# A change to a kernel

A Trainium2 kernel in raw Bass. Each change is traced through the code before it is run; then its result is given, and at the end why.

## The inputs

From the reference program:

~~~python
D_MODEL = 1024
BATCH = 1
SEQ = 1024
DEPTH = 1
DEC_BATCH = 8
DEC_SEQ = 1
PAST_LEN = 2048
PAGE_SIZE = 128
HEAD_DIM = 64
MIX_WIDTH = D_MODEL
N_HEADS_A = MIX_WIDTH // 2 // HEAD_DIM
N_HEADS_B = MIX_WIDTH // 2 // HEAD_DIM
N_KV_B = N_HEADS_B // 4
GQA_GROUP = N_HEADS_B // N_KV_B
A_PATTERNS = ((128, 1), (512, 4), (2048, 16))
A_WINDOW_MAX = 2048
B_WINDOW = 128
BLK = 128
D_FF = 2816
NUM_BUCKETS = 32
MAX_DISTANCE = 2048
N_HEADS_TOTAL = N_HEADS_A + N_HEADS_B
ALPHA = (2 * DEPTH) ** 0.25
BETA = (8 * DEPTH) ** -0.25
LN_EPS = 1e-5
NEG = -1e30
SCALE = HEAD_DIM ** -0.5
PROJ_COLS = 3 * N_HEADS_A * HEAD_DIM + N_HEADS_B * HEAD_DIM + 2 * N_KV_B * HEAD_DIM
kernel_name = "hymba_dilated_swa_sink_macaron_deepnorm_step"
~~~

The reference program's inputs, by name, type and shape:

~~~text
x_prompt: float32 [1, 1024, 1024]
x_sample: float32 [8, 1, 1024]
cache_a_k: float32 [1, 8, 2048, 8, 64]
cache_a_v: float32 [1, 8, 2048, 8, 64]
cache_b_k: float32 [1, 8, 128, 2, 64]
cache_b_v: float32 [1, 8, 128, 2, 64]
c_prompt: float32 [1, 1024]
c_sample: float32 [8, 1024]
rel_bias: float32 [32, 16]
w_ada: float32 [1, 1024, 9216]
b_ada: float32 [1, 9216]
ffn1_wg: float32 [1, 1024, 2816]
ffn1_wu: float32 [1, 1024, 2816]
ffn1_wd: float32 [1, 2816, 1024]
w_in: float32 [1, 1024, 2304]
w_out: float32 [1, 1024, 1024]
sinks: float32 [1, 8]
ffn2_wg: float32 [1, 1024, 2816]
ffn2_wu: float32 [1, 1024, 2816]
ffn2_wd: float32 [1, 2816, 1024]
ln_g: float32 [1, 3, 1024]
ln_b: float32 [1, 3, 1024]
~~~

## The kernel

This version passes the check below. Parts that the changes do not touch are left out, as marked.

~~~python
import math
from contextlib import ExitStack
import numpy as np
import concourse.bass as bass
from concourse import mybir
P = 128
D = 1024
KT = D // P
TP = 1024
NS = 8
T = TP + NS
TB = TP // P
NG = 3
# ... lines 14 to 16 left out
FT = FF // P
CH = FT // 2
HD = 64
NH = 8
PT = 18
TQA, TKA, TVA, TQB, TKB, TVB = 0, 4, 8, 12, 16, 17
MODS = 9
MT = MODS * KT
NC1 = 1 + NS
# ... lines 26 to 36 left out
        self.nc, self.base = nc, (nc.sbuf_base + 31) // 32 * 32
    def at(self, name, shape, dtype, offset):
        size = 4 * int(np.prod(shape[1:]))
        assert offset % 32 == 0 and self.base + offset + size <= self.nc.sbuf_usable_end, (name, offset, size)
        return self.nc.alloc_sbuf_tensor_at(name, shape, dtype, offset=self.base + offset)
# ... lines 42 to 60 left out
EXT = 3 * P
EXTA = TP + P
# ... lines 63 to 65 left out
    for kind, step in enumerate(STEPS_OF):
# ... lines 67 to 85 left out
def build(nc, io):
    ctx = ExitStack()
    with ctx:
        arena = Arena(nc)
        def sem(name):
            return ctx.enter_context(nc.semaphore(name))
        def dram(name, shape):
            return nc.dram_tensor(name, shape, F32, kind="Internal").ap()
        off = 0
        Y = arena.at("Y", [P, KT, T], F32, off); off += 4 * KT * T
        HOFF = off
# ... lines 97 to 101 left out
        def weight_slot(o):
            s = len(Whi)
            Whi.append(arena.at(f"Whi{s}", [P, KT, P], F32R, o))
            Wlo.append(arena.at(f"Wlo{s}", [P, KT, P], F32R, o + wbytes))
            return o + 2 * wbytes
        off = weight_slot(weight_slot(off))
        RAW = []
        for i in range(3):
            RAW.append(arena.at(f"RAW{i}", [P, KT, P], F32, off)); off += wbytes
        ident = arena.at("ident", [P, P], F32, off); off += 4 * P
        meanw = arena.at("meanw", [P, P], F32, off); off += 4 * P
        modT = arena.at("modT", [P, MT, NC1], F32, off); off += 4 * MT * NC1
# ... lines 114 to 121 stand in the diff
        yS = arena.at("yS", [P, KT, NS], F32, off); off += 4 * KT * NS
        yv = arena.at("yv", [P, 2, KT], F32, off); off += 4 * 2 * KT
        epst = arena.at("epst", [P, 8], F32, off); off += 32
        off = up32(off)
        BIG = off
        projT = arena.at("projT", [P, PT, T], F32, BIG)
        PROJ_END = BIG + up32(4 * PT * T)
        SIL, GF = [], []
        for i in range(2):
            SIL.append(arena.at(f"SIL{i}", [P, TG], F32, off)); off += up32(4 * TG)
# ... lines 132 to 137 stand in the diff
        for s in range(4):
            off = weight_slot(off)
        LNOFF = off
# ... lines 141 to 147 stand in the diff
            NT.append(arena.at(f"NT{i}", [P, KT, TG], F32, o)); o += 4 * KT * TG
        RSTD = []
        for g in range(NG):
            RSTD.append(arena.at(f"RSTD{g}", [P, TG], F32, o)); o += up32(4 * TG)
        SQ = arena.at("SQ", [P, KT, T], F32, HOFF + 4 * KT * T)
        XTOK = arena.at("XTOK", [P, TB, D], F32, HOFF)
# ... lines 154 to 159 stand in the diff
        bank = [psum[:, i, :] for i in range(8)]
        MISC = 7
        def group(g):
            return slice(g * TG, (g + 1) * TG)
        def mm3(pe, out, whi, wlo, xhi, xlo, first, last):
# ... lines 165 to 174 stand in the diff
        class Stream:
            def __init__(self, name):
                self.hi, self.ready = sem(name + "_w_hi"), sem(name + "_w_ready")
        class FFN:
            def __init__(self, n):
                self.n = n
                self.w = Stream(f"ffn{n}")
                self.up_done, self.down_done = sem(f"ffn{n}_up_done"), sem(f"ffn{n}_down_done")
                self.silu_done, self.gf_done = sem(f"ffn{n}_silu_done"), sem(f"ffn{n}_gf_done")
                self.g_hi, self.g_ready = sem(f"ffn{n}_g_hi"), sem(f"ffn{n}_g_ready")
                self.y_evac = sem(f"ffn{n}_y_evac")
# ... lines 186 to 194 left out
        ffn = {1: FFN(1), 2: FFN(2)}
# ... lines 196 to 204 left out
        ORDER = ["ffn1", "proj", "wout", "ffn2"]
        proj_done, proj_evac = sem("proj_done"), sem("proj_evac")
        wout_done, wout_evac = sem("wout_done"), sem("wout_evac")
        ln_mean, ln_centered, ln_squared, ln_var = (sem(x) for x in ("ln_mean", "ln_centered", "ln_squared", "ln_var"))
        ln_std, ln_rstd, ln_scaled, ln_hi = (sem(x) for x in ("ln_std", "ln_rstd", "ln_scaled", "ln_hi"))
        ln_lo, ln_y, ln_small = (sem(x) for x in ("ln_lo", "ln_y", "ln_small"))
        resid_done = sem("resid_done")
        class Norm:
            def __init__(self, i):
                self.i, self.norm, self.mod = i, i > 0, i < 3
            def at(self, g):
                return NG * self.i + g + 1
            def n_at(self, g):
                return NG * (self.i - 1) + g + 1
            def half_at(self, g, half):
                return 2 * (NG * self.i + g) + half + 1
        init = Norm(0)
# ... lines 222 to 228 left out
        def split_hi(act, phase, slot, raw, use):
            act.wait_ge(raw_in[raw], use * RAW_STEP[phase] + RAW_STEP[phase] + RAW_BEFORE[phase][raw])
            act.activation(Whi[slot][:, :, :], RAW[raw][:, :, :], ACT.Copy).then_inc(W[phase].hi, 1)
# ... lines 232 to 235 left out
        def after_phase(sp, phase):
            i = ORDER.index(phase)
            if i:
                before = ORDER[i - 1]
                ring = 3 if before.startswith("ffn") else 2
                sp.wait_ge(W[before].ready, PIECES[before] + ring)
        def ffn_fetch_chunk(sp, x, c, slots=range(6)):
            for s in slots:
                fetch(sp, f"ffn{x.n}", x.source(2 * c, s), 6 * c + s, s % 3, 2 * c + s // 3)
# ... lines 245 to 248 left out
                eng.wait_ge(x.down_done, UNIT_D * c + UNIT_D)
        def ffn_split_hi(act, x, c, s):
            ffn_slot_free(act, x, c, s)
# ... lines 252 to 259 stand in the diff
                    if g == 0:
                        pe.wait_ge(x.w.ready, 6 * c + 3 + 2 * (j + 1))
                    if j == 0:
                        pe.wait_ge(ln_lo, INPUT[f"ffn{x.n}"].half_at(g, 1))
                    pe.wait_ge(x.gf_done, 6 * c + u + 1)
                    for bk, s in ((gate, 2 * j), (up, 2 * j + 1)):
                        for k in range(KT):
# ... lines 267 to 274 stand in the diff
                for d in range(KT):
                    v = KT * g + d
                    bk = bank[4 + v % 3]
                    pe.wait_ge(x.y_evac, UNIT_D * c + v + 1)
                    for j in range(2):
# ... lines 280 to 287 stand in the diff
        def ffn_act(act, x, c, more):
            for u in range(6):
                act.wait_ge(x.up_done, 6 * c + u + 7)
# ... lines 291 to 294 left out
                act.activation(Ghi[u // 3][:, group(u % 3)], GF[u % 2][:, :], ACT.Copy).then_inc(x.g_hi, 1)
                if more and u == 2:
                    for s in (0, 1):
                        ffn_split_hi(act, x, c + 1, s)
# ... lines 299 to 305 stand in the diff
                dve.wait_ge(x.silu_done, 6 * c + u + 1)
# ... lines 307 to 316 stand in the diff
                    bk = bank[4 + v % 3]
                    n = TG if g < NG - 1 else PG
                    cols = slice(g * TG, g * TG + n)
                    dve.wait_ge(x.down_done, UNIT_D * c + v + UNIT_D + 1)
                    last = dve.scalar_tensor_tensor(Y[:, d, cols], bk[:, 0:n], G9[:, d, 0:1], Y[:, d, cols],
                                                    ALU.mult, ALU.add)
# ... lines 323 to 330 stand in the diff
            for u in range(6):
                j, g = u // 3, u % 3
                pool.wait_ge(x.g_hi, 6 * c + u + 1)
                pool.tensor_tensor(Glo[j][:, group(g)], GF[u % 2][:, :], Ghi[j][:, group(g)].bitcast(F32),
                                   ALU.subtract).then_inc(x.g_ready, 1)
                if more and u == 2:
                    for s in (0, 1):
                        ffn_split_lo(pool, x, c + 1, s)
# ... lines 339 to 378 stand in the diff
            o = MT + (3 * KT if what == "b" else 0) + i * KT
            return vecT[:, o:o + KT]
        prep_steps = [0]
        def prep(dve, shift, scale, norm, last_norm=False):
            def step(ins):
                prep_steps[0] += 1
                ins.then_inc(mod_prep, 1)
                dve.wait_ge(mod_prep, prep_steps[0])
            if scale is not None:
                step(dve.tensor_scalar(A9[:, :, :], mod(scale), 1.0, None, ALU.add))
            if norm is None:
                step(dve.tensor_copy(B9[:, :, :], mod(shift)))
                return
            g, b = lnv("g", norm), lnv("b", norm)
            if scale is not None:
                step(dve.tensor_tensor(B9[:, :, :], A9[:, :, :], b.unsqueeze(2).to_broadcast([P, KT, NC1]), ALU.mult))
                step(dve.tensor_tensor(B9[:, :, :], B9[:, :, :], mod(shift), ALU.add))
                step(dve.tensor_tensor(A9[:, :, :], A9[:, :, :], g.unsqueeze(2).to_broadcast([P, KT, NC1]), ALU.mult))
            a = 1.0 if last_norm else ALPHA
            step(dve.tensor_scalar(yv[:, 0, :], g, a, None, ALU.mult))
            step(dve.tensor_scalar(yv[:, 1, :], b, a, None, ALU.mult))
        def prep_gate(dve, which, factor):
            for ins in (lambda: dve.tensor_scalar(G9[:, :, :], mod(which), factor, None, ALU.mult),
                        lambda: dve.memset(yS[:, :, :], 0.0)):
                prep_steps[0] += 1
                ins().then_inc(mod_prep, 1)
                dve.wait_ge(mod_prep, prep_steps[0])
        def samples_in(dve):
            for ins in (lambda: dve.tensor_tensor(yS[:, :, :], yS[:, :, :], G9[:, :, 1:], ALU.mult),
                        lambda: dve.tensor_tensor(Y[:, :, TP:], Y[:, :, TP:], yS[:, :, :], ALU.add)):
                prep_steps[0] += 1
                ins().then_inc(mod_prep, 1)
# ... lines 411 to 415 left out
        def mean_pe(pe, n, g):
            sum_pe(pe, bank[MEAN_BANK[g]][:, 0:TG], lambda k: Y[:, k, group(g)]).then_inc(ln_mean, 1)
        def var_pe(pe, n, g):
            pe.wait_ge(ln_squared, n.n_at(g))
            sum_pe(pe, bank[VAR_BANK[g]][:, 0:TG], lambda k: SQ[:, k, group(g)]).then_inc(ln_var, 1)
# ... lines 421 to 435 left out
        def scaled(dve, n, g):
            def step(ins):
                small_steps[0] += 1
                ins.then_inc(ln_small, 1)
                dve.wait_ge(ln_small, small_steps[0])
            cols = PG if g == NG - 1 and n.mod else TG
            own = slice(g * TG, g * TG + cols)
            if n.norm:
                dve.wait_ge(ln_std, n.n_at(g))
                dve.reciprocal(RSTD[g][:, :], RSTD[g][:, :]).then_inc(ln_rstd, 1)
                dve.wait_ge(ln_rstd, n.n_at(g))
                dve.wait_ge(ln_centered, n.n_at(g))
            if n.mod and g == 2:
                dve.wait_ge(ln_lo, n.half_at(0, 1))
            if n.mod and g == NG - 1:
                ys, ts = Y[:, :, TP:], NT[g % 2][:, :, PG:]
                if n.norm:
                    step(dve.tensor_tensor(ts, ys, RSTD[g][:, PG:].unsqueeze(1).to_broadcast([P, KT, NS]), ALU.mult))
                    step(dve.tensor_tensor(ts, ts, A9[:, :, 1:], ALU.mult))
                else:
                    step(dve.tensor_tensor(ts, ys, A9[:, :, 1:], ALU.mult))
                step(dve.tensor_tensor(ts, ts, B9[:, :, 1:], ALU.add))
            if not n.norm:
                for k in range(KT):
                    last = dve.tensor_scalar(NT[g % 2][:, k, 0:cols], Y[:, k, own], A9[:, k, 0:1], B9[:, k, 0:1],
                                             ALU.mult, ALU.add)
                    if k % 4 == 3:
                        last.then_inc(ln_scaled, 1)
                return
            for k in range(KT):
                out = NT[g % 2][:, k, 0:cols] if n.mod else Y[:, k, own]
                gain = A9[:, k, 0:1] if n.mod else yv[:, 0, k:k + 1]
                last = dve.scalar_tensor_tensor(out, Y[:, k, own], gain, RSTD[g][:, 0:cols], ALU.mult, ALU.mult)
                if k % 4 == 3:
                    last.then_inc(ln_small if n.mod else ln_scaled, 1)
            if n.mod:
                for k in range(KT):
                    if k % 4 == 0:
                        small_steps[0] += 1
                        dve.wait_ge(ln_small, small_steps[0])
                    last = dve.tensor_scalar(NT[g % 2][:, k, 0:cols], NT[g % 2][:, k, 0:cols], B9[:, k, 0:1], None, ALU.add)
                    if k % 4 == 3:
                        last.then_inc(ln_scaled, 1)
# ... lines 479 to 487 left out
        def norm_y(dve, n, g):
            dve.wait_ge(ln_scaled, n.half_at(g, 1))
# ... lines 490 to 503 left out
        def square(act, n, g):
            act.wait_ge(ln_centered, n.n_at(g))
            act.activation(SQ[:, :, group(g)], Y[:, :, group(g)], ACT.Square).then_inc(ln_squared, 1)
        def std(act, n, g):
            act.wait_ge(ln_var, n.n_at(g))
            act.activation(RSTD[g][:, :], bank[VAR_BANK[g]][:, 0:TG], ACT.Sqrt, bias=epst[:, 0:1]).then_inc(ln_std, 1)
        def input_hi(act, n, g, half):
            ks = slice(4 * half, 4 * half + 4)
            act.wait_ge(ln_scaled, n.half_at(g, half))
            if n.mod:
                last = act.activation(Hhi[:, ks, group(g)], NT[g % 2][:, ks, :], ACT.Copy)
            else:
                for k in range(KT)[ks]:
                    y = Y[:, k, group(g)]
                    last = act.activation(y, y, ACT.Identity, bias=yv[:, 1, k:k + 1])
            last.then_inc(ln_hi, 1)
        def norm_act(act, n):
            if not n.norm:
# ... lines 522 to 527 stand in the diff
            std(act, n, 0)
            if n.i == 1:
# ... lines 530 to 538 left out
            if n.i == 3:
                out_half(act, 0, 1)
# ... lines 541 to 553 stand in the diff
                act.wait_ge(done, NG * (2 * i + j) - NG)
            split_hi(act, phase, j, j, i)
        def pair_pe(pe, phase, done, evac, i, h_numbers, h_sem):
            for j in range(2):
                pe.wait_ge(W[phase].ready, 2 * i + j + 3)
                for g in range(NG):
# ... lines 560 to 562 left out
                    for k in range(KT):
                        last = mm3(pe, bank[u][:, 0:TG], Whi[j][:, k, :], Wlo[j][:, k, :],
                                   Hhi[:, k, group(g)], Hlo[:, k, group(g)], k == 0, k == KT - 1)
                    last.then_inc(done, 1)
        def proj_fetch(sp, i):
            for j in range(2):
                sp.wait_ge(W["proj"].ready, 2 * i + j + 1)
                for k in (0, 4):
                    sp.dma_start(RAW[j][:, k:k + 4, :], win[:, k:k + 4, bass.ds((2 * i + j) * P, P)]).then_inc(raw_in[j], 16)
# ... lines 572 to 594 left out
        out_ready, out_pe, out_act = sem("out_ready"), sem("out_pe"), sem("out_act")
        out_slot = [sem(f"out_slot{i}") for i in range(4)]
        OUT_BANKS = ((3, 4), (0, 1))
        def wout_dve(dve, i):
            for j in range(2):
                for g in range(NG):
                    n = TG if g < NG - 1 else PG
                    d, cols = 2 * i + j, slice(g * TG, g * TG + n)
                    bk = bank[NG * j + g]
                    dve.wait_ge(wout_done, 6 * i + NG * j + g + 1)
                    last = dve.scalar_tensor_tensor(Y[:, d, cols], bk[:, 0:n], G9[:, d, 0:1], Y[:, d, cols],
                                                    ALU.mult, ALU.add)
                    if g == NG - 1:
                        last = dve.tensor_tensor(yS[:, d, :], yS[:, d, :], bk[:, PG:TG], ALU.add)
                    last.then_inc(wout_evac, 1)
        SCALE = HD ** -0.5
        bias_rows = dram("bias_rows", (P, NH * EXT))
# ... lines 612 to 622 stand in the diff
        VT = arena.at("VT", [P, TB, 10, HD], F32, o); o += 4 * TB * 10 * HD
        BIASA = arena.at("BIASA", [P, NH, TP], F32, o); o += 4 * NH * TP
# ... lines 625 to 628 left out
        assert o <= HOFF + 8 * KT * T
        o = MODROWOFF
# ... lines 631 to 646 left out
        kv_turned, kv_evac = sem("kv_turned"), sem("kv_evac")
        k_stored = [sem(f"k_stored{i}") for i in range(4)]
        v_stored = sem("v_stored")
        bb_in, ba_in, nsink_set = sem("bb_in"), sem("ba_in"), sem("nsink_set")
        s_done, s_read, exp_done = sem("s_done"), sem("s_read"), sem("exp_done")
        sink_sum, sink_exp, den_sum, rden_done, normed = (sem(x) for x in (
            "sink_sum", "sink_exp", "den_sum", "rden_done", "normed"))
        t_done, pv_done, o_evac_b, o_evac_a = sem("t_done"), sem("pv_done"), sem("o_evac_b"), sem("o_evac_a")
        t_evac = [sem("t_evac_act"), sem("t_evac_dve")]
        mix_split_hi, mix_split = sem("mix_split_hi"), sem("mix_split")
# ... lines 657 to 672 left out
        def scores_pe(pe, u, st):
# ... lines 674 to 688 left out
            else:
                t, first = u // TB - 1, 512 * st
# ... lines 691 to 696 left out
        def scores_dve(dve, u, st):
# ... lines 698 to 712 left out
            for e in range(2):
# ... lines 714 to 721 left out
                else:
                    first = 512 * st
# ... lines 724 to 730 left out
            if is_b(u) and st == 1:
                dve.wait_ge(s_read, 2 * m + 2)
                dve.tensor_tensor(U_SINK[:, u % 3, :], U_NEG[:, u % 3, :], sinkb[:, :], ALU.add).then_inc(sink_sum, 1)
# ... lines 734 to 752 left out
        def recip_dve(dve, u):
# ... lines 754 to 757 left out
            if is_b(u):
                dve.wait_ge(sink_exp, u + 1)
                dve.tensor_tensor(U_DEN[:, u % 3, :], U_DEN[:, u % 3, :], U_SINK[:, u % 3, :], ALU.add).then_inc(den_sum, 1)
# ... lines 761 to 911 left out
        def kv_sp(sp, b):
# ... lines 913 to 915 left out
            if b == TB - 1:
                sp.dma_start(io["bk_prompt"][0, 0].rearrange("t h d -> t (h d)"), KST[3][:, 512:640]).then_inc(out_stored, 16)
                sp.dma_start(io["bv_prompt"][0, 0], VT[:, b, NH:, 0:HD]).then_inc(out_stored, 16)
        def table_b_sp(sp):
            sp.wait_ge(bias_spread, 32)
            sp.dma_start(BIASB[:, :, :], bass.AP(bias_rows.tensor, P - 1, [[NH * EXT - 1, P], [EXT, NH], [1, 2 * P]])).then_inc(bb_in, 16)
            sp.dma_start(sinkb[:, :], bass.AP(io["sinks"].tensor, 0, [[0, P], [1, NH]])).then_inc(bb_in, 16)
        def table_a_sp(sp):
            sp.dma_start(BIASA[:, :, :], bass.AP(joint_rows.tensor, P - 1, [[NH * EXTA - 1, P], [EXTA, NH], [1, TP]])).then_inc(ba_in, 16)
# ... lines 925 to 955 left out
        samp_pe, samp_act, samp_dve = sem("samp_pe"), sem("samp_act"), sem("samp_dve")
        samp_done, new_out, new_in = (sem(x) for x in ("samp_done", "new_out", "new_in"))
        q_spread, q_copied, prd_own = sem("q_spread"), sem("q_copied"), sem("prd_own")
        samp_in = [sem(f"samp_in{i}") for i in range(3)]
        sampv_in = [sem(f"sampv_in{i}") for i in range(3)]
        BY_DVE = (2, 5)
        samp_tables = sem("samp_tables")
        prd_done, red_done, sampv_done = sem("prd_done"), sem("red_done"), sem("sampv_done")
# ... lines 964 to 980 left out
        def samp_outs_sp(sp):
            sp.wait_ge(samp_dve, samp_at["rows"])
            for name, t, w in (("ak_sample", TKA, 4), ("av_sample", TVA, 4), ("bk_sample", TKB, 1), ("bv_sample", TVB, 1)):
                sp.dma_start(io[name][0].rearrange("n t h d -> (n t) (h d)"), RS[:, t * P:(t + w) * P]).then_inc(out_stored, 16)
        def samp_tables_sp(sp):
            sp.wait_ge(kv_turned, TB)
            sp.wait_ge(bias_out, 80)
            sp.dma_start(who[:, :], io["const_who"]).then_inc(samp_tables, 16)
            sp.dma_start(SV1[:, SINK], bass.AP(io["sinks"].tensor, 0, [[0, NS], [1, NH], [1, 1]])).then_inc(samp_tables, 16)
            for k in range(4):
                sp.dma_start(SBIAS[:, k, :], bass.AP(bias_heads.tensor, k * NH * EXT + P - 1,
                                                     [[0, NS], [EXT, NH], [1, P + 1]])).then_inc(samp_tables, 16)
        def samp_new_sp(sp):
# ... lines 994 to 996 left out
            for a in range(2):
                sp.dma_start(SV1[:, 14 + a:15 + a], bass.AP(new_rows.tensor, a * ROWS, [[1, ROWS], [1, 1]])).then_inc(new_in, 16)
# ... lines 999 to 1016 left out
        def samp_sum_dve(dve, n):
# ... lines 1018 to 1024 left out
            dve.tensor_reduce(sT[:, 3, n, :], PRDB[n % 2][:, :, :], AXX, ALU.add).then_inc(red_done, 1)
# ... lines 1026 to 1070 left out
        def samp_dve_run(dve):
            def step(name, ins):
                ins.then_inc(samp_dve, 1)
# ... lines 1074 to 1097 left out
            step("bias", dve.tensor_tensor(SR[:, :, 0:P], bank[0][0:ROWS, :].rearrange("p (s k) -> p s k", s=4),
                                           SBIAS[:, :, 0:P], ALU.add))
# ... lines 1100 to 1138 left out
        def samp_act_run(act):
# ... lines 1140 to 1143 left out
            act.activation(SV1[:, EXPSINK], SV1[:, SINK], ACT.Exp, bias=SV1[:, 3:4]).then_inc(samp_act, 1)
        def out_half(eng, b, half):
# ... lines 1146 to 1151 left out
            out = dst[0:rows, half * 512:(half + 1) * 512]
            if half:
# ... lines 1154 to 1158 left out
        def _(sp):
            VA = VROW
            sp.dma_start(CROW[0:KT, :], io["c_prompt"].rearrange("n (k p) -> (n k) p", p=P)).then_inc(rows_in, 16)
            sp.dma_start(CROW[KT:, :], io["c_sample"].rearrange("n (k p) -> (n k) p", p=P)).then_inc(rows_in, 16)
# ... lines 1163 to 1195 stand in the diff
            for t in range(4):
                query_b_fetch(sp, t)
            proj_fetch(sp, PT // 2 - 1)
# ... lines 1199 to 1224 left out
            for b in range(TB):
                sp.wait_ge(out_ready, b + 1)
                sp.dma_start(io["y_prompt"][0, b * P:(b + 1) * P, :], OUTT[b % 4][:, :]).then_inc(out_slot[b % 4], 16)
            sp.wait_ge(out_ready, TB + 1)
            sp.dma_start(io["y_sample"].rearrange("n t d -> (n t) d"), OUTS[:, :]).then_inc(out_stored, 16)
# ... lines 1230 to 1233 left out
        def _(pool):
            pool.memset(ident[:, :], 0.0).then_inc(const_ready, 1)
            pool.wait_ge(const_ready, 1)
            pool.affine_select(out=ident[:, :], in_=ident[:, :], compare_op=ALU.not_equal, fill=1.0, base=0,
                               pattern=[[-1, P]], channel_multiplier=1).then_inc(const_ready, 1)
            pool.memset(meanw[:, :], 1.0 / D).then_inc(const_ready, 1)
            pool.memset(epst[:, :], EPS).then_inc(const_ready, 1)
            for name in ORDER:
                pool.sem_inc(W[name].ready, 3 if name.startswith("ffn") else 2)
# ... lines 1243 to 1251 stand in the diff
            for j in range(2):
                split_lo(pool, "proj", j, j, j)
            norm_pool(pool, ln[1])
            with pool.Fori(1, PT // 2) as i:
# ... lines 1256 to 1272 left out
            for s in range(6):
                ffn_split_lo(pool, ffn[2], 0, s)
            norm_pool(pool, ln[2])
            with pool.Fori(0, CH - 1) as c:
                ffn_pool(pool, ffn[2], c, True)
            ffn_pool(pool, ffn[2], CH - 1, False)
        XU = TB // 4 * KT
        @block.scalar
        def _(act):
            act.wait_ge(setup_pe, 2)
            act.wait_ge(setup_dve, 1)
            act.activation(siluT[:, :, 0:NC1].rearrange("p k n -> p n k"),
# ... lines 1285 to 1296 stand in the diff
                ffn_act(act, ffn[1], c, True)
            ffn_act(act, ffn[1], CH - 1, False)
            act.wait_ge(ffn[1].up_done, 6 * CH + 6)
# ... lines 1300 to 1302 left out
            with act.Fori(0, PT // 2 - 1) as i:
# ... lines 1304 to 1330 left out
            act.wait_ge(ffn[2].up_done, 6 * CH + 6)
# ... lines 1332 to 1335 left out
        def _(dve):
# ... lines 1337 to 1339 left out
            dve.sem_inc(ada_evac, 1)
            dve.sem_inc(proj_evac, 6)
            dve.sem_inc(wout_evac, 6)
            dve.memset(siluT[:, :, :], 0.0).then_inc(setup_dve, 1)
# ... lines 1344 to 1372 stand in the diff
            prep(dve, 3, 4, 0)
            prep_gate(dve, 5, 1.0)
            norm_dve(dve, ln[1])
# ... lines 1376 to 1380 left out
            with dve.Fori(0, KT // 2) as i:
# ... lines 1382 to 1393 left out
            dve.wait_ge(ffn[2].y_evac, UNIT_D * CH + 3)
# ... lines 1395 to 1401 left out
        def _(pe):
# ... lines 1403 to 1405 left out
            pe.sem_inc(ada_done, 3)
            pe.wait_ge(const_ready, 4)
            pe.wait_ge(rows_in, 80)
            nv = MT + 6 * KT
            pe.transpose(bank[0][:, 0:nv], VROW[:, :], ident[0:nv, 0:nv]).then_inc(setup_pe, 1)
# ... lines 1411 to 1446 stand in the diff
            with pe.Fori(0, PT // 2) as i:
                pair_pe(pe, "proj", proj_done, proj_evac, i, lo, ln_lo)
            pe.wait_ge(proj_evac, NG * PT + 6)
# ... lines 1450 to 1469 left out
            for b in range(TB + 1):
                cols = slice(b * P, (b + 1) * P) if b < TB else slice(TP, T)
                rows = P if b < TB else NS
                pe.wait_ge(ln_hi, ln[3].half_at(min((b * P + rows - 1) // TG, NG - 1), 1))
# ... lines 1474 to 1479 left out
def kernel(**inputs):
# ... lines 1481 to 1485 left out
    arrays, io = {}, {}
    for name, a in list(inputs.items()) + list(constants().items()):
        a = _np.ascontiguousarray(a)
        arrays[f"in_{name}"] = a
        io[name] = nc.dram_tensor(f"in_{name}", a.shape, _mybir.dt.from_np(a.dtype), kind="ExternalInput").ap()
    for name, shape in OUTPUTS:
        io[name] = nc.dram_tensor(f"out_{name}", shape, _mybir.dt.float32, kind="ExternalOutput").ap()
# ... lines 1493 to 1495 left out
~~~

## The check

Each version is built for the chip and then run in the instruction-level simulator with its race detector on. The run must end, and the outputs must be finite and agree with the reference within bounds. A version can fail by a data race, a semaphore race, a deadlock, NaN or inf, wrong values, a read of memory that it has not written, or a refusal by the build. The simulator fills memory that was never written with NaN and refuses most reads of bytes that still belong to an earlier tile.

## Change 1, to the kernel above

~~~diff
--- before.py
+++ after.py
@@ -114,8 +114,7 @@
         vecT = arena.at("vecT", [P, MT + 6 * KT], F32, off); off += 4 * (MT + 6 * KT)
         SILUOFF = off
         siluT = arena.at("siluT", [P, KT, 32], F32, off); off += 4 * KT * 32
-        MODROWOFF = off
-        modrow = arena.at("modrow", [96, 2 * P], F32, off); off += 4 * 2 * P
+        MODROWOFF = off; off += 4 * 2 * P
         A9 = arena.at("A9", [P, KT, NC1], F32, off); off += 4 * KT * NC1
         B9 = arena.at("B9", [P, KT, NC1], F32, off); off += 4 * KT * NC1
         G9 = arena.at("G9", [P, KT, NC1], F32, off); off += 4 * KT * NC1
@@ -132,6 +131,7 @@
         for i in range(2):
             GF.append(arena.at(f"GF{i}", [P, TG], F32, off)); off += up32(4 * TG)
         Ghi, Glo = [], []
+        GOFF = off
         for j in range(2):
             Ghi.append(arena.at(f"Ghi{j}", [P, T], F32R, off)); off += 4 * T
             Glo.append(arena.at(f"Glo{j}", [P, T], F32R, off)); off += 4 * T
@@ -141,7 +141,7 @@
         ADA = []
         o = LNOFF
         for i in range(3):
-            ADA.append(arena.at(f"ADA{i}", [P, KT, 2 * P], F32, o)); o += 4 * KT * 2 * P
+            ADA.append(arena.at(f"ADA{i}", [P, KT // 2, 512], F32, o)); o += 2 * KT * 512
         o = LNOFF
         NT = []
         for i in range(2):
@@ -154,6 +154,11 @@
         XSMP = arena.at("XSMP", [NS, D], F32, HOFF + 4 * TB * D)
         VROW = arena.at("VROW", [MT + 6 * KT, P], F32, HOFF + 4 * TB * D + 4 * D)
         CROW = arena.at("CROW", [NC1 * KT, P], F32, HOFF + 4 * TB * D + 4 * D + 4 * P)
+        o = HOFF + 4 * TB * D + 4 * D + 8 * P
+        ADA4 = [arena.at("ADA4_0", [P, KT, 512], F32, o), arena.at("ADA4_1", [P, KT, 512], F32, LNOFF),
+                arena.at("ADA4_2", [P, KT, 512], F32, LNOFF + 16384), arena.at("ADA4_3", [P, KT, 512], F32, GOFF)]
+        modrow = arena.at("modrow", [96, 512], F32, LNOFF + 32768)
+        TABLES = o + 16384
         OUTT = [arena.at(f"OUTT{i}", [P, D], F32, HOFF + 4 * D * i) for i in range(4)]
         OUTS = arena.at("OUTS", [NS, D], F32, HOFF + 16 * D)
         psum = ctx.enter_context(nc.psum_tensor("psum", [P, 8, 512], F32))
@@ -165,10 +170,13 @@
             pe.matmul(out, whi, xhi, start=first, stop=False)
             pe.matmul(out, whi, xlo, start=False, stop=False)
             return pe.matmul(out, wlo, xhi, start=False, stop=last)
-        rows_in, x_in, const_ready = sem("rows_in"), sem("x_in"), sem("const_ready")
+        rows_in, xs_in, const_ready = sem("rows_in"), sem("xs_in"), sem("const_ready")
+        x_in = [sem(f"x_in{h}") for h in range(2)]
         setup_pe, setup_act, setup_dve = sem("setup_pe"), sem("setup_act"), sem("setup_dve")
+        ada4_in = [sem(f"ada4_in{i}") for i in range(4)]
         ada_in = [sem(f"ada_in{i}") for i in range(3)]
         ada_done, ada_evac, ada_turned = sem("ada_done"), sem("ada_evac"), sem("ada_turned")
+        ada4_done = sem("ada4_done")
         mod_prep = sem("mod_prep")
         raw_in = [sem(f"raw_in{i}") for i in range(3)]
         out_stored = sem("out_stored")
@@ -252,8 +260,10 @@
             split_hi(act, f"ffn{x.n}", s, s % 3, 2 * c + s // 3)
         def ffn_split_lo(pool, x, c, s):
             split_lo(pool, f"ffn{x.n}", s, s % 3, 6 * c + s)
-        def ffn_pe(pe, x, c, ada=None, norm=None):
+        def ffn_pe(pe, x, c, ada=(), norm=None):
             for j in range(2):
+                if j and len(ada) == 2:
+                    ada_pe(pe, *ada[0])
                 for g in range(NG):
                     u = 3 * j + g
                     gate, up = bank[2 * (u % 2)], bank[2 * (u % 2) + 1]
@@ -267,8 +277,8 @@
                             last = mm3(pe, bk[:, 0:TG], Whi[s][:, k, :], Wlo[s][:, k, :],
                                        Hhi[:, k, group(g)], Hlo[:, k, group(g)], k == 0, k == KT - 1)
                     last.then_inc(x.up_done, 1)
-            if ada is not None:
-                ada_pe(pe, ada)
+            if ada:
+                ada_pe(pe, *ada[-1])
             pe.wait_ge(x.w.ready, 6 * c + 3 + 6)
             for g in range(NG):
                 pe.wait_ge(x.g_ready, 6 * c + g + 6)
@@ -280,8 +290,8 @@
                         last = mm3(pe, bk[:, 0:TG], Whi[4 + j][:, d, :], Wlo[4 + j][:, d, :],
                                    Ghi[j][:, group(g)], Glo[j][:, group(g)], j == 0, j == 1)
                     last.then_inc(x.down_done, 1)
-                if ada is not None and g == 0:
-                    ada_turn_pe(pe, ada)
+                    if v == 2 and ada and ada[-1][2]:
+                        ada_turn_pe(pe, ada[-1][0])
                 if norm is not None and g:
                     pe.wait_ge(x.y_evac, UNIT_D * (CH - 1) + KT * g + 3)
                     mean_pe(pe, norm, g - 1)
@@ -299,7 +309,7 @@
             if more:
                 for s in range(2, 6):
                     ffn_split_hi(act, x, c + 1, s)
-        def ffn_dve(dve, x, c, ada=None, before=None, norm=None):
+        def ffn_dve(dve, x, c, ada=(), before=None, norm=None):
             for u in range(6):
                 if before is not None and u < NG:
                     norm_y(dve, before, u)
@@ -307,10 +317,15 @@
                 dve.wait_ge(x.g_ready, 6 * c + u + 1)
                 dve.tensor_tensor(GF[u % 2][:, :], SIL[u % 2][:, :], bank[2 * (u % 2) + 1][:, 0:TG],
                                   ALU.mult).then_inc(x.gf_done, 1)
-            if ada is not None:
-                ada_dve(dve, ada)
+            turns = ada and ada[-1][2]
+            if turns:
+                ada_dve(dve, ada[-1][0])
             if before is not None:
                 dve.wait_ge(ln_y, before.at(NG - 1))
+            if len(ada) == 2:
+                ada_turn_dve(dve, *ada[-1][:2])
+                dve.wait_ge(ada_evac, 2 * ada[-1][0] + 7)
+                prep_gate(dve, 2, 0.5)
             for g in range(NG):
                 for d in range(KT):
                     v = KT * g + d
@@ -323,8 +338,8 @@
                     if g == NG - 1:
                         last = dve.tensor_tensor(yS[:, d, :], yS[:, d, :], bk[:, PG:TG], ALU.add)
                     last.then_inc(x.y_evac, 1)
-                if ada is not None and g == 0:
-                    ada_turn_dve(dve, ada)
+                    if d == 2 and g == 0 and turns and len(ada) == 1:
+                        ada_turn_dve(dve, *ada[-1][:2])
                 if norm is not None and g == 1:
                     center(dve, norm, 0)
         def ffn_pool(pool, x, c, more):
@@ -339,40 +354,66 @@
             if more:
                 for s in range(2, 6):
                     ffn_split_lo(pool, x, c + 1, s)
-        ADA_FIRST = 4
-        ADA_ALL = MT // 6
         wada = io["w_ada"][0].rearrange("(k p) n -> p k n", p=P)
-        def ada_fetch(sp, m):
+        def ada4_fetch(sp, pair, half):
+            ks = slice(4 * half, 4 * half + 4)
+            for b in (2 * pair, 2 * pair + 1):
+                sp.dma_start(ADA4[b][:, ks, :], wada[:, ks, b * 512:b * 512 + 512]).then_inc(ada4_in[2 * pair + half], 16)
+        def ada4_pe(pe, pair):
+            pe.wait_ge(ada_evac, 2 * pair + 1)
+            for k in range(KT):
+                if k % 4 == 0:
+                    pe.wait_ge(ada4_in[2 * pair + k // 4], 32)
+                for i in range(2):
+                    last = pe.matmul(bank[MISC][32 * i:32 * i + 32, :], siluT[:, k, :], ADA4[2 * pair + i][:, k, :],
+                                     start=(k == 0), stop=(k == KT - 1))
+            last.then_inc(ada4_done, 1)
+            pe.wait_ge(ada_evac, 2 * pair + 2)
+            for j in range(4):
+                last = pe.transpose(bank[MISC][:, 64 * j:64 * j + 64], modrow[0:64, j * P:(j + 1) * P],
+                                    ident[0:64, 0:64])
+            last.then_inc(ada_turned, 1)
+        def mod_add(dve, first, blocks):
+            out = modT[:, bass.ds(4 * first, 4 * blocks), :].rearrange("p (i j) n -> p i j n", j=4)
+            bias = vecT[:, bass.ds(4 * first, 4 * blocks)].rearrange("p (i j) -> p i j", j=4)
+            turned = bank[MISC][:, 0:128 * blocks].rearrange("p (j i n) -> p i j n", j=4, i=blocks)[:, :, :, 0:NC1]
+            for i in range(blocks):
+                last = dve.tensor_tensor(out[:, i], turned[:, i], bias[:, i].unsqueeze(2).to_broadcast([P, 4, NC1]),
+                                         ALU.add)
+            last.then_inc(ada_evac, 1)
+        def ada4_dve(dve, pair):
+            dve.wait_ge(ada4_done, pair + 1)
+            dve.tensor_copy(modrow[0:64, :], bank[MISC][0:64, :]).then_inc(ada_evac, 1)
+            dve.wait_ge(ada_turned, pair + 1)
+            mod_add(dve, 2 * pair, 2)
+        def ada_fetch(sp, base, q, half):
             for i in range(3):
-                sp.wait_ge(ada_done, 3 * m + i + 1)
-                sp.dma_start(ADA[i][:, :, :], wada[:, :, bass.ds((6 * m + 2 * i) * P, 2 * P)]).then_inc(ada_in[i], 16)
-        def ada_pe(pe, m):
-            pe.wait_ge(ada_evac, 2 * m + 1)
+                sp.wait_ge(ada_done, 3 * q + i + 1)
+                sp.dma_start(ADA[i][:, :, :], wada[:, 4 * half:4 * half + 4, bass.ds((base + i) * 512, 512)]
+                             ).then_inc(ada_in[i], 16)
+        def ada_pe(pe, group, base, half):
+            if half == 0:
+                pe.wait_ge(ada_evac, 2 * group + 5)
             for i in range(3):
-                pe.wait_ge(ada_in[i], 16 * m + 16)
-            for k in range(KT):
+                pe.wait_ge(ada_in[i], 32 * group + 16 * half + 16)
+            for k in range(4):
                 for i in range(3):
-                    ins = pe.matmul(bank[MISC][32 * i:32 * i + 32, 0:2 * P], siluT[:, k, :], ADA[i][:, k, :],
-                                    start=(k == 0), stop=(k == KT - 1))
-                    if k == KT - 1:
+                    ins = pe.matmul(bank[MISC][32 * i:32 * i + 32, :], siluT[:, 4 * half + k, :], ADA[i][:, k, :],
+                                    start=(half == 0 and k == 0), stop=(half == 1 and k == 3))
+                    if k == 3:
                         ins.then_inc(ada_done, 1)
-        def ada_turn_pe(pe, m):
-            pe.wait_ge(ada_evac, 2 * m + 2)
-            for j in range(2):
+        def ada_turn_pe(pe, group):
+            pe.wait_ge(ada_evac, 2 * group + 6)
+            for j in range(4):
                 last = pe.transpose(bank[MISC][:, 96 * j:96 * j + 96], modrow[:, j * P:(j + 1) * P],
                                     ident[0:96, 0:96])
             last.then_inc(ada_turned, 1)
-        def ada_dve(dve, m):
-            dve.wait_ge(ada_done, 3 * m + 6)
-            dve.tensor_copy(modrow[:, :], bank[MISC][0:96, 0:2 * P]).then_inc(ada_evac, 1)
-        def ada_turn_dve(dve, m):
-            dve.wait_ge(ada_turned, m + 1)
-            for j in range(2):
-                bias = vecT[:, bass.ds(6 * m + j, 3, step=2)].unsqueeze(2).to_broadcast([P, 3, NC1])
-                last = dve.tensor_tensor(modT[:, bass.ds(6 * m + j, 3, step=2), :],
-                                         bank[MISC][:, 96 * j:96 * j + 96].rearrange("p (i n) -> p i n", n=32)[:, :, 0:NC1],
-                                         bias, ALU.add)
-            last.then_inc(ada_evac, 1)
+        def ada_dve(dve, group):
+            dve.wait_ge(ada_done, 6 * group + 9)
+            dve.tensor_copy(modrow[:, :], bank[MISC][0:96, :]).then_inc(ada_evac, 1)
+        def ada_turn_dve(dve, group, base):
+            dve.wait_ge(ada_turned, group + 3)
+            mod_add(dve, base, 3)
         def mod(i):
             return modT[:, i * KT:(i + 1) * KT, :]
         def lnv(what, i):
@@ -522,6 +563,7 @@
                 for g in range(NG):
                     for half in range(2):
                         input_hi(act, n, g, half)
+                    split_hi(act, "ffn1", 3 + g, g, 1)
                 return
             square(act, n, 0)
             square(act, n, 1)
@@ -541,13 +583,15 @@
                 out_half(act, 1, 1)
             input_hi(act, n, 2, 0)
             input_hi(act, n, 2, 1)
-        def norm_pool(pool, n):
+        def norm_pool(pool, n, split_after=None):
             for g in range(NG):
                 for half in range(2):
                     ks = slice(4 * half, 4 * half + 4)
                     pool.wait_ge(ln_hi, n.half_at(g, half))
                     pool.tensor_tensor(Hlo[:, ks, group(g)], NT[g % 2][:, ks, :], Hhi[:, ks, group(g)].bitcast(F32),
                                        ALU.subtract).then_inc(ln_lo, 1)
+                if split_after and g in split_after:
+                    ffn_split_lo(pool, ffn[1], 0, split_after[g])
         win = io["w_in"][0].rearrange("(k p) n -> p k n", p=P)
         def pair_split_hi(act, phase, done, i, j):
             if done is not None:
@@ -612,11 +656,11 @@
         joint_rows = dram("joint_rows", (P, NH * EXTA))
         bias_heads = dram("bias_heads", (4, NH * EXT))
         joint_heads = dram("joint_heads", (1, NH * EXTA))
-        HOT = arena.at("HOT", [33, 4, EXT], F32, BIG)
-        REL = arena.at("REL", [33, 2 * NH], F32, BIG + 4 * 4 * EXT)
-        HOTJ = arena.at("HOTJ", [33, EXTA], F32, BIG + 4 * 4 * EXT + 64)
-        BROW = arena.at("BROW", [2 * NH, 4, EXT], F32, PROJ_END + 6656)
-        BROWJ = arena.at("BROWJ", [2 * NH, EXTA], F32, PROJ_END + 6656 + 16 * EXT)
+        HOT = arena.at("HOT", [33, 4, EXT], F32, TABLES)
+        REL = arena.at("REL", [33, 2 * NH], F32, TABLES + 4 * 4 * EXT)
+        HOTJ = arena.at("HOTJ", [33, EXTA], F32, TABLES + 4 * 4 * EXT + 64)
+        BROW = arena.at("BROW", [2 * NH, 4, EXT], F32, TABLES)
+        BROWJ = arena.at("BROWJ", [2 * NH, EXTA], F32, TABLES + 16 * EXT + 64)
         rel_in, bias_mm, bias_ev, one_set = (sem(x) for x in ("rel_in", "bias_mm", "bias_ev", "one_set"))
         bias_out, bias_spread = sem("bias_out"), sem("bias_spread")
         o = HOFF
@@ -1163,33 +1207,45 @@
             sp.dma_start(VA[0:MT, :], io["b_ada"].rearrange("l (k p) -> (l k) p", p=P)).then_inc(rows_in, 16)
             sp.dma_start(VA[MT:MT + 3 * KT, :], io["ln_g"].rearrange("l i (k p) -> (l i k) p", p=P)).then_inc(rows_in, 16)
             sp.dma_start(VA[MT + 3 * KT:, :], io["ln_b"].rearrange("l i (k p) -> (l i k) p", p=P)).then_inc(rows_in, 16)
-            ada_fetch(sp, 0)
-            sp.dma_start(XTOK[:, :, :], io["x_prompt"][0].rearrange("(b p) d -> p b d", p=P)).then_inc(x_in, 16)
-            sp.dma_start(XSMP[:, :], io["x_sample"].rearrange("n t d -> (n t) d")).then_inc(x_in, 16)
+            for h in range(2):
+                sp.dma_start(XTOK[:, 4 * h:4 * h + 4, :], io["x_prompt"][0, 512 * h:512 * h + 512].rearrange(
+                    "(b p) d -> p b d", p=P)).then_inc(x_in[h], 16)
+            sp.dma_start(XSMP[:, :], io["x_sample"].rearrange("n t d -> (n t) d")).then_inc(xs_in, 16)
             sp.dma_start(HOT[:, :, :], io["const_hot"]).then_inc(rel_in, 16)
             sp.dma_start(HOTJ[:, :], io["const_joint"]).then_inc(rel_in, 16)
             sp.wait_ge(one_set, 1)
             sp.dma_start(REL[0:32, :], io["rel_bias"]).then_inc(rel_in, 16)
+            ada4_fetch(sp, 0, 0)
+            ada4_fetch(sp, 0, 1)
+            ada4_fetch(sp, 1, 0)
             ffn_fetch_chunk(sp, ffn[1], 0, range(0, 3))
-            ada_fetch(sp, 1)
-            ada_fetch(sp, 2)
-            ffn_fetch_chunk(sp, ffn[1], 0, range(3, 6))
-            ada_fetch(sp, 3)
+            ada4_fetch(sp, 1, 1)
             sp.wait_ge(bias_ev, 1)
             for k in range(4):
                 h = NH if k == 3 else 0
                 sp.dma_start(bias_heads[k].rearrange("(h e) -> h e", h=NH), BROW[h:h + NH, k, :]).then_inc(bias_out, 16)
             sp.dma_start(joint_heads.rearrange("o (h e) -> (o h) e", h=NH), BROWJ[0:NH, :]).then_inc(bias_out, 16)
+            ffn_fetch_chunk(sp, ffn[1], 0, range(3, 6))
+            sp.wait_ge(ln_lo, init.half_at(NG - 1, 1))
+            ada_fetch(sp, 4, 0, 0)
+            ada_fetch(sp, 4, 1, 1)
+            ffn_fetch_chunk(sp, ffn[1], 1)
+            ada_fetch(sp, 7, 2, 0)
             sp.wait_ge(bias_out, 80)
             sp.dma_start(bias_rows, bass.AP(bias_heads.tensor, 3 * NH * EXT, [[0, P], [1, NH * EXT]])).then_inc(bias_spread, 16)
             sp.dma_start(joint_rows, bass.AP(joint_heads.tensor, 0, [[0, P], [1, NH * EXTA]])).then_inc(bias_spread, 16)
-            sp.wait_ge(ln_lo, init.half_at(NG - 1, 1))
-            ada_fetch(sp, ADA_FIRST)
-            with sp.Fori(0, ADA_ALL - ADA_FIRST - 1) as c:
-                ffn_fetch_chunk(sp, ffn[1], c + 1)
-                ada_fetch(sp, c + ADA_FIRST + 1)
-            with sp.Fori(ADA_ALL - ADA_FIRST - 1, CH - 1) as c:
-                ffn_fetch_chunk(sp, ffn[1], c + 1)
+            ffn_fetch_chunk(sp, ffn[1], 2)
+            ada_fetch(sp, 7, 3, 1)
+            with sp.Fori(2, 4) as g:
+                ffn_fetch_chunk(sp, ffn[1], 2 * g - 1)
+                ada_fetch(sp, 3 * g + 4, 2 * g, 0)
+                ffn_fetch_chunk(sp, ffn[1], 2 * g)
+                ada_fetch(sp, 3 * g + 4, 2 * g + 1, 1)
+            for half in range(2):
+                ffn_fetch_chunk(sp, ffn[1], 7 + half)
+                ada_fetch(sp, 15, 8 + half, half)
+            with sp.Fori(9, CH) as c:
+                ffn_fetch_chunk(sp, ffn[1], c)
             after_phase(sp, "proj")
             with sp.Fori(0, TQB // 2) as i:
                 proj_fetch(sp, i)
@@ -1243,9 +1299,11 @@
             for n in (1, 2):
                 pool.sem_inc(ffn[n].g_ready, 2)
             pool.memset(REL[:, :], 1.0).then_inc(one_set, 1)
-            for s in range(6):
+            for s in range(3):
                 ffn_split_lo(pool, ffn[1], 0, s)
-            norm_pool(pool, init)
+            pool.wait_ge(bias_out, 80)
+            norm_pool(pool, init, {1: 3, 2: 4})
+            ffn_split_lo(pool, ffn[1], 0, 5)
             with pool.Fori(0, CH - 1) as c:
                 ffn_pool(pool, ffn[1], c, True)
             ffn_pool(pool, ffn[1], CH - 1, False)
@@ -1285,12 +1343,12 @@
                            bank[1][:, 0:NC1 * KT].rearrange("p (n k) -> p n k", k=KT), ACT.Silu).then_inc(setup_act, 1)
             for u in range(XU):
                 act.wait_ge(setup_pe, 3 + u)
-                k, h = u // 2, u % 2
+                k, h = u % KT, u // KT
                 act.activation(Y[:, k, h * 512:(h + 1) * 512], bank[2 + u % 4][:, :], ACT.Copy).then_inc(setup_act, 1)
             act.wait_ge(setup_pe, 3 + XU)
             act.activation(Y[:, :, TP:], bank[6][:, 0:KT * NS].rearrange("p (k n) -> p k n", n=NS),
                            ACT.Copy).then_inc(setup_act, 1)
-            for s in range(6):
+            for s in range(3):
                 split_hi(act, "ffn1", s, s % 3, s // 3)
             norm_act(act, init)
             with act.Fori(0, CH - 1) as c:
@@ -1344,29 +1402,28 @@
             dve.wait_ge(setup_pe, 1)
             dve.tensor_copy(vecT[:, :], bank[0][:, 0:MT + 6 * KT]).then_inc(setup_dve, 1)
             dve.wait_ge(setup_dve, 2)
-            with dve.Fori(0, ADA_FIRST) as m:
-                ada_dve(dve, m)
-                ada_turn_dve(dve, m)
-            dve.wait_ge(ada_evac, 2 * ADA_FIRST + 1)
-            prep(dve, 0, 1, None)
-            prep_gate(dve, 2, 0.5)
-            dve.wait_ge(setup_act, 2 + XU)
-            scaled(dve, init, 0)
-            scaled(dve, init, 1)
             dve.wait_ge(bias_mm, 1)
             for k in range(4):
                 dve.tensor_copy(BROW[:, k, :], bank[3 + k][0:2 * NH, 0:EXT])
             for k in range(3):
                 last = dve.tensor_copy(BROWJ[:, k * EXT:(k + 1) * EXT], bank[k][0:2 * NH, 0:EXT])
             last.then_inc(bias_ev, 1)
-            scaled(dve, init, 2)
-            ffn_dve(dve, ffn[1], 0, ADA_FIRST, before=init)
-            with dve.Fori(1, ADA_ALL - ADA_FIRST) as c:
-                ffn_dve(dve, ffn[1], c, c + ADA_FIRST)
-            with dve.Fori(ADA_ALL - ADA_FIRST, CH - 1) as c:
-                ffn_dve(dve, ffn[1], c)
+            ada4_dve(dve, 0)
+            ada4_dve(dve, 1)
+            dve.wait_ge(ada_evac, 5)
+            prep(dve, 0, 1, None)
+            dve.wait_ge(setup_act, 2 + XU)
+            for g in range(NG):
+                scaled(dve, init, g)
+            ffn_dve(dve, ffn[1], 0, ((0, 4, 0), (0, 4, 1)), before=init)
+            with dve.Fori(1, 4) as g:
+                ffn_dve(dve, ffn[1], 2 * g - 1, ((g, 3 * g + 4, 0),))
+                ffn_dve(dve, ffn[1], 2 * g, ((g, 3 * g + 4, 1),))
+            for half in range(2):
+                ffn_dve(dve, ffn[1], 7 + half, ((4, 15, half),))
+            ffn_dve(dve, ffn[1], 9)
             ffn_dve(dve, ffn[1], CH - 1, norm=ln[1])
-            dve.wait_ge(ada_evac, 2 * ADA_ALL + 1)
+            dve.wait_ge(ada_evac, 15)
             dve.wait_ge(ffn[1].y_evac, UNIT_D * CH + 3)
             samples_in(dve)
             dve.sem_inc(resid_done, 1)
@@ -1411,36 +1468,39 @@
             nc_ = NC1 * KT
             pe.transpose(bank[1][:, 0:nc_], CROW[:, :], ident[0:nc_, 0:nc_]).then_inc(setup_pe, 1)
             pe.wait_ge(setup_act, 1)
-            ada_pe(pe, 0)
-            ada_turn_pe(pe, 0)
-            pe.wait_ge(x_in, 32)
             for u in range(XU):
-                k, h = u // 2, u % 2
+                k, h = u % KT, u // KT
+                if k == 0:
+                    pe.wait_ge(x_in[h], 16)
                 if u >= 4:
                     pe.wait_ge(setup_act, 1 + u - 3)
                 for b in range(4):
                     last = pe.transpose(bank[2 + u % 4][:, b * P:(b + 1) * P],
                                         XTOK[:, 4 * h + b, k * P:(k + 1) * P], ident[:, :])
                 last.then_inc(setup_pe, 1)
+            pe.wait_ge(xs_in, 16)
             for k in range(KT):
                 last = pe.transpose(bank[6][:, k * NS:(k + 1) * NS], XSMP[:, k * P:(k + 1) * P],
                                     ident[0:NS, 0:NS])
             last.then_inc(setup_pe, 1)
-            with pe.Fori(1, ADA_FIRST) as m:
-                ada_pe(pe, m)
-                ada_turn_pe(pe, m)
             pe.wait_ge(rel_in, 48)
+            pe.wait_ge(setup_dve, 2)
             pe.wait_ge(setup_act, 2 + XU)
             for k in range(4):
                 pe.matmul(bank[3 + k][0:2 * NH, 0:EXT], REL[:, :], HOT[:, k, :], start=True, stop=True)
             for k in range(3):
                 last = pe.matmul(bank[k][0:2 * NH, 0:EXT], REL[:, :], HOTJ[:, k * EXT:(k + 1) * EXT], start=True, stop=True)
             last.then_inc(bias_mm, 1)
+            ada4_pe(pe, 0)
+            ada4_pe(pe, 1)
             pe.wait_ge(bias_ev, 1)
-            with pe.Fori(0, ADA_ALL - ADA_FIRST) as c:
-                ffn_pe(pe, ffn[1], c, c + ADA_FIRST)
-            with pe.Fori(ADA_ALL - ADA_FIRST, CH - 1) as c:
-                ffn_pe(pe, ffn[1], c)
+            ffn_pe(pe, ffn[1], 0, ((0, 4, 0), (0, 4, 1)))
+            with pe.Fori(1, 4) as g:
+                ffn_pe(pe, ffn[1], 2 * g - 1, ((g, 3 * g + 4, 0),))
+                ffn_pe(pe, ffn[1], 2 * g, ((g, 3 * g + 4, 1),))
+            for half in range(2):
+                ffn_pe(pe, ffn[1], 7 + half, ((4, 15, half),))
+            ffn_pe(pe, ffn[1], 9)
             ffn_pe(pe, ffn[1], CH - 1, norm=ln[1])
             norm_pe(pe, ln[1])
             lo = [ln[1].half_at(g, 1) for g in range(NG)]
~~~

### Trace

1. The hunks, in order.
- `modrow` leaves `MODROWOFF`; the space stays reserved.
- `GOFF` names the start of `Ghi`/`Glo`.
- `ADA[i]` becomes [128,4,512], still 8192 bytes.
- New `ADA4[0..3]`, [128,8,512], 16384 bytes each: in the H region, at `LNOFF`, `LNOFF+16384` and `GOFF`. `modrow` is [96,512] at `LNOFF+32768`; `TABLES = o + 16384`.
- Semaphores: `x_in[0..1]`, `xs_in`, `ada4_in[0..3]`, `ada4_done`.
- `ffn_pe`, `ffn_dve`: `ada` is a tuple of (group, base, half); the turn moves to `v == 2`; `prep_gate(dve, 2, 0.5)` moves into chunk 0.
- New `ada4_*` and `mod_add`; `ada_*` work in K halves on bank 7, 512 columns.
- `norm_act`, `norm_pool`: splits of slots 3 to 5 are interleaved with the first norm.
- `HOT`, `REL`, `HOTJ`, `BROW`, `BROWJ` move to `TABLES`, `BROW` over `HOT` and `BROWJ` over `HOTJ`.
- SP, Pool, ACT, DVE and PE programs are reordered; ADA loops are partly unrolled.

2. Layout. `XTOK` takes 32768 bytes, `XSMP` 4096, `VROW` and `CROW` 512 each, so `o = HOFF+37888`. `ADA4_0` ends at 54272 = `TABLES`. `HOT` is 16·384 = 6144 bytes, `REL` 64, `HOTJ` 4·1152 = 4608, ending at 65088, under `8*KT*T` = 66048. These bytes lie in the `Hlo` half, which begins at 33024 if `Hlo` follows `Hhi` as `SQ` suggests. `ADA4_3` covers `Ghi`/`Glo` (4·4128 = 16512), 128 bytes short of slot 2. With TG = 1032/3 = 344, `NT` takes 22016 bytes and `RSTD` 3·1376, ending at `LNOFF+26144`; `modrow` at 32768..34816 clears them and is inside `projT` (74304 bytes from `BIG`).

3. `BROW` over `HOT`. DVE writes after `wait_ge(bias_mm, 1)`, raised by the last table matmul. The Trainium skill, "TensorE: Matmul & The Clock Gate", states that matmuls finish in program order, so all reads of `HOT` and `HOTJ` are over. `REL` at 6144..6208 lies between the two copies, untouched.

4. Table matmuls write banks 0 to 6. `pe.wait_ge(setup_dve, 2)` covers the `vecT` read of bank 0, and `setup_act >= 2 + XU` covers banks 1 to 6. `pe.wait_ge(bias_ev, 1)` still precedes the FFN's use of them.

5. Does Pool write `Hlo` over live tables, `VROW`, `CROW` or `ADA4_0`? `pool.wait_ge(bias_out, 80)` means the five stores of `BROW`/`BROWJ` landed. `ln_hi` follows `ln_scaled`, which follows `ada_evac >= 5`, which follows both `ada4_pe` calls. The same chain keeps `NT` writes off `ADA4_1` and `ADA4_2`, and keeps `Ghi` writes off `ADA4_3`. `Hhi` over `XTOK` follows `setup_act >= 2 + XU`.

6. x transposes. XU = 16; u = 0..7 read blocks 0..3 after `x_in[0] >= 16`, u = 8..15 blocks 4..7 after `x_in[1]`. ACT uses the same `k, h`; `XSMP` has its own `xs_in`, one DMA per semaphore.

7. `ada4_in`: pair 0 half 0 puts two DMAs on index 0, and PE waits for the full 32 at k = 0; k = 4 waits on index 1. Pair 1 uses indices 2 and 3. `siluT` is covered by `setup_act` and `setup_dve >= 2`. The two groups sit in partitions 0..31 and 32..63; the Trainium skill, "PSUM — Partial Sum Buffer", states that groups in different quadrants of one bank are independent, and a 512-column fp32 output fits one bank.

8. `ada_evac` starts at 1. Pair 0: PE waits 1; copy gives 2; PE waits 2, transposes; `mod_add` gives 3. Pair 1: waits 3 and 4, ends at 5. Group 0: PE waits 5, copy 6, turn waits 6, add 7. Group 4: waits 13 and 14, ends at 15, matching `wait_ge(ada_evac, 15)`. `ada_turned` is 2 after the pairs, so group g waits g+3. `ada_done` starts at 3; group g ends at 3+6g+6, as `ada_dve` waits.

9. `ada_in`. Fetch q waits `ada_done >= 3q+i+1`: q = 1, i = 0 needs 4, the last read of `ADA[0]` in half 0. PE waits `32*group + 16*half + 16` = 16(q+1): q = 9 gives 160. One DMA per slot is in flight. SP's q runs 0,1,2,3, then 4..7 with bases 10 and 13, then 8, 9 with base 15, as on PE and DVE. Blocks 0..15 and 15..17 cover 18·512 = 9216 columns; block 15 is rewritten with equal values by DVE. `ADA` over `NT` stays behind `wait_ge(ln_lo, init.half_at(NG-1, 1))`.

10. `mod_add` index. Transpose j writes column 32·blocks·j + 32i + n; the view `(j i n)` over 128·blocks columns gives n = 32. Tile 4(first+i)+j matches columns 512(first+i)+128j. One PSUM input per DVE op. `mod(0)` and `mod(1)` are tiles 0..15, from the pairs. `mod(2)` is tiles 16..23, from group 0, read after `ada_evac >= 7`, and `G9` is first read in the loop that follows `prep_gate`.

11. An open group across chunks: half 0 in chunk 2g−1, half 1 in chunk 2g with `start=False`. Between them the printed FFN code writes banks 0..3 and `4 + v % 3`; bank 7 keeps its bits and sums.

12. Deadlock in chunk 0? PE's j = 1 needs fetch q = 0, gated by `ln_lo`, which needs `bias_out` 80; those stores wait `bias_ev`, raised before `ada4_dve`, after all four `ada4_fetch` calls were issued. DVE blocks on `ada_turned >= 3` before evacuating; PE reaches `v == 2` with `y_evac` waits of 1, 2, 3, met by the preset of 3 that `UNIT_D * CH + 3` implies. `g_ready >= 6` needs only ACT and Pool work through u = 3. ACT's chunk-1 split at u = 2 needs chunk 1's fetch, behind q = 1, behind PE's `ada[0]`, which runs once g = 0..2 of j = 0 are issued. No cycle there.

13. Interleaved splits. ACT splits slot 3+g after group g; SP fetches slots 3..5 before its `ln_lo` wait. Pool's order is lo 3 after g = 1, lo 4 after g = 2, then lo 5, so `ready` counts keep piece order. ACT's `input_hi` for g = 2 needs `scaled(2)`, which needs `ln_lo` of group 0, which precedes Pool's lo 3. Slot 4's fetch needs piece 1's lo, done earlier. The waits inside `fetch` and `split_lo` are left out.

14. Later chunks. Turn at `v == 2` waits for the `ada_dve` copy, issued before DVE's evacuation loop; DVE's turn after d = 2 waits `down_done` for v = 2, then `ada_turned`. The next `modrow` copy follows `ada_done`, behind those transposes on PE. Removed Fori loops took only `ada_evac`, `ada_in` and `ada_done` waits, all replaced.

15. Weighing. Counts, indices and aliases agree on the printed lines; no fault was found. The riskiest new access is Pool's `Hlo` write over `BROW`/`BROWJ` while their stores read, closed by `pool.wait_ge(bias_out, 80)`; next is `NT` over `ADA4_1`, closed by `dve.wait_ge(ada4_done, pair + 1)`. A race through the many new aliases is the remaining risk. The forecast is a pass.

Verdict before the run: it passes the check (chance of passing: 66 in 100).

### Result

The version passed the check. It also gave the right result on a Trainium2 chip.

## Why change 1 passed

A near version failed with a data race:

~~~text
PsumBankConflict: PSUM bank conflict (core 0): PE WRITE(psum) and the earlier DVE READ(psum) both use PSUM bank 0, partitions 0-31, and nothing orders them: the earlier instruction is DVE instruction #2 and engine PE is only synchronized with DVE instructions through #1.
Prior Instruction I-2398 : DVE TensorCopy wait:S[setup_pe]>=1 out=[dt.float32@vecT_62_set:[[120, 128], [1, 120]]] in=[dt.float32@psum_set:[[4096, 128], [1, 120]]]  update:S[setup_dve]++1
[cut]
~~~

From that version to this one:

~~~diff
--- before.py
+++ after.py
@@ -1485,4 +1485,5 @@
             last.then_inc(setup_pe, 1)
             pe.wait_ge(rel_in, 48)
+            pe.wait_ge(setup_dve, 2)
             pe.wait_ge(setup_act, 2 + XU)
             for k in range(4):
~~~

The most fragile place is PSUM bank 0. DVE reads it in `dve.tensor_copy(vecT[:, :], bank[0][:, 0:MT + 6 * KT])` (72 + 48 = 120 columns, I-2398), which takes `setup_dve` from 1 to 2. PE's next write to it in the printed code is the `HOTJ` matmul for k = 0, `bank[k][0:2 * NH, 0:EXT]`: partitions 0 to 15, the quadrant 0-31 in the message.

Before the change, `ada_turn_pe(pe, 0)` waited for `ada_evac >= 2`. DVE raised that after `dve.wait_ge(setup_dve, 2)`, so the copy was ordered indirectly. The change puts the table matmuls ahead of all ADA work and that chain is gone. `rel_in` counts DMAs. `setup_act` carries only ACT's `wait_ge(setup_dve, 1)`, the `siluT` memset, which fits the message's "synchronized with DVE instructions through #1". The added `pe.wait_ge(setup_dve, 2)` restores the order; the near version lacks it.

The rule is in the message and in the Trainium skill, "PSUM — Partial Sum Buffer": two engines on one bank and quadrant need a semaphore between them, or, if they access it at once, the chip raises a collision error and reads can return wrong data. The near version on a chip: not run.

The trace in hindsight. Step 4 decided it, closing bank 0 with `pe.wait_ge(setup_dve, 2)`; step 15 ranked other accesses above it.

Step 2, "is inside `projT`", is false: `LNOFF` = `BIG` + 5504 + 16512 + 32768 = `BIG`+54784, so `modrow` spans 87552..89600, past `projT`'s 74304.

Step 12, "needs only ACT and Pool work": DVE's `GF` products for u = 0..3 are needed too; they precede DVE's `ada_turned` wait.

Step 14, "only `ada_evac`, `ada_in` and `ada_done` waits": `ada_turn_dve` also waited on `ada_turned`.

Steps 2 (TG, `Hlo` offset), 12 (`y_evac` preset) and 13 (`fetch`, `split_lo` waits) rested on left-out lines. The run settles the alias-race and deadlock doubts.

To carry over. When a block of PE work is moved earlier, past waits that used to precede it, list each other engine's last access, read or write, to each PSUM bank it writes and find the semaphore value that orders that access in the new order. A removed wait may have covered another engine's read indirectly.
